# A change to a kernel

A Trainium2 kernel in raw Bass for eight cores. Each change is traced through the code before it is run; then its result is given, and at the end why.

## The inputs

From the reference program:

~~~python
D_MODEL = 1024
BATCH = 8
SEQ = 2048
DEPTH = 4
DEC_BATCH = 128
DEC_SEQ = 4
PAST_LEN = 16384
PAGE_SIZE = 128
W_A = D_MODEL
N_BLK_A = 8
BLK_A = W_A // N_BLK_A
W_B = D_MODEL
CONV_A = 4
CONV_B = 3
LRU_C = 8.0
ALPHA = (2.0 * DEPTH) ** 0.25
BETA = (8.0 * DEPTH) ** -0.25
LN_EPS = 1e-6
N_IN = 2 * W_A + 4 * W_B + 2 * D_MODEL
SPLITS = (W_A, 2 * W_A, 2 * W_A + W_B, 2 * W_A + 2 * W_B, 2 * W_A + 3 * W_B,
          2 * W_A + 4 * W_B, 2 * W_A + 4 * W_B + D_MODEL)
kernel_name = "hybrid_rglru_shortconv_adaln_deepnorm_step"
def setup_inputs(seed: int = 0) -> dict:
    key = jax.random.key(seed)
    ks = jax.random.split(key, 24)
    nrm = jax.random.normal
    f32 = jnp.float32
    a0 = jax.random.uniform(ks[12], (DEPTH, W_A), f32, 0.9, 0.999)
    return {
        "x_prompt": nrm(ks[0], (BATCH, SEQ, D_MODEL), f32),
        "x_sample": nrm(ks[1], (DEC_BATCH, DEC_SEQ, D_MODEL), f32),
        "state_rglru_h": 0.5 * nrm(ks[2], (DEPTH, DEC_BATCH, W_A), f32),
        "state_rglru_conv": nrm(ks[3], (DEPTH, DEC_BATCH, CONV_A - 1, W_A), f32),
        "state_sconv": 0.5 * nrm(ks[4], (DEPTH, DEC_BATCH, CONV_B - 1, W_B), f32),
        "c_prompt": nrm(ks[5], (BATCH, D_MODEL), f32),
        "c_sample": nrm(ks[6], (DEC_BATCH, D_MODEL), f32),
        "w_c": 0.5 * D_MODEL ** -0.5 * nrm(ks[7], (DEPTH, D_MODEL, 3 * D_MODEL), f32),
        "b_c": 0.01 * nrm(ks[8], (DEPTH, 3 * D_MODEL), f32),
        "w_in": D_MODEL ** -0.5 * nrm(ks[9], (DEPTH, D_MODEL, N_IN), f32),
        "conv_a_w": CONV_A ** -0.5 * nrm(ks[10], (DEPTH, CONV_A, W_A), f32),
        "conv_a_b": 0.01 * nrm(ks[11], (DEPTH, W_A), f32),
        "w_r": BLK_A ** -0.5 * nrm(ks[13], (DEPTH, N_BLK_A, BLK_A, BLK_A), f32),
        "b_r": 0.01 * nrm(ks[14], (DEPTH, W_A), f32),
        "w_i": BLK_A ** -0.5 * nrm(ks[15], (DEPTH, N_BLK_A, BLK_A, BLK_A), f32),
        "b_i": 0.01 * nrm(ks[16], (DEPTH, W_A), f32),
        "lru_lambda": jnp.log(a0) - jnp.log1p(-a0),
        "conv_b_w": CONV_B ** -0.5 * nrm(ks[17], (DEPTH, CONV_B, W_B), f32),
        "w_a_out": BETA * W_A ** -0.5 * nrm(ks[18], (DEPTH, W_A, D_MODEL), f32),
        "w_b_out": BETA * W_B ** -0.5 * nrm(ks[19], (DEPTH, W_B, D_MODEL), f32),
        "w_o": BETA * D_MODEL ** -0.5 * nrm(ks[20], (DEPTH, D_MODEL, D_MODEL), f32),
        "ln_g": 1.0 + 0.05 * nrm(ks[21], (DEPTH, D_MODEL), f32),
        "ln_b": 0.01 * nrm(ks[22], (DEPTH, D_MODEL), f32),
    }
~~~

## The kernel

This version passes the check below. Parts that the changes do not touch are left out, as marked.

~~~python
import contextlib
import numpy as np
import concourse.bass as bass
import concourse.mybir as mybir
from concourse.bass_utils import run_bass_kernel_spmd
F32 = mybir.dt.float32
BF16 = mybir.dt.bfloat16
AF = mybir.ActivationFunctionType
ALU = mybir.AluOpType
D = 1024
NCH = 8
DEPTH = 4
NCORES = 8
SEQ = 2048
NSB = 16
ST = 4
ALPHA = (2.0 * DEPTH) ** 0.25
LN_EPS = 1e-6
UNITS_PER_LAYER = 45
TW = 1088
NWB = 6
DMA_US = 3.3
class Buf:
    __slots__ = ("name", "w", "rs", "const", "solo")
    def __init__(self, name, solo=False):
        self.name = name
        self.solo = solo
        self.w = None
        self.rs = []
        self.const = False
class Op:
    __slots__ = ("eng", "fn", "deps", "sem", "val", "inc", "cost", "lat", "tbl", "idx", "start", "finish", "dma", "lock", "xfer")
ENGS = ("pe", "act", "dve", "pool", "sp")
SYNC_LAT = 0.08
TBL_SWITCH = 1.3
WINDOW = 100
PRIO_Q = 0.4
HOLD = 8
class Prog:
    def __init__(self, nc, stack):
        self.nc = nc
        self.stack = stack
        self.q = {e: [] for e in ENGS}
        self.esem = {e: stack.enter_context(nc.semaphore("sem_" + e)) for e in ENGS}
        self.dsem = {}
        self.dcnt = {}
        self.finals = []
        self.nops = 0
    def add(self, eng, fn, reads=(), writes=(), dma=None, cost=0.3, lat=0.0, tbl=0, lock=False, xfer=0.0):
        deps = []
        for b in reads:
            if b.w is not None:
                deps.append(b.w)
            if b.solo:
                deps.extend(r for r in b.rs if r.eng != eng)
        for b in writes:
            if b.w is not None:
                deps.append(b.w)
            deps.extend(b.rs)
        op = Op()
        op.eng = eng
        op.fn = fn
        op.cost = cost
        op.lat = lat
        op.tbl = tbl
        op.idx = self.nops
        self.nops += 1
        op.dma = dma
        op.lock = lock
        op.xfer = xfer
        op.start = None
        op.finish = None
        if dma is None:
            op.sem = self.esem[eng]
            op.val = None
            op.inc = 1
        else:
            if dma not in self.dsem:
                self.dsem[dma] = self.stack.enter_context(self.nc.semaphore("dsem_" + dma))
                self.dcnt[dma] = 0
            self.dcnt[dma] += 16
            op.sem = self.dsem[dma]
            op.val = self.dcnt[dma]
            op.inc = 16
        seen = set()
        dl = []
        for d in deps:
            if id(d) not in seen and d is not op:
                seen.add(id(d))
                dl.append(d)
        op.deps = dl
        for b in reads:
            if not b.const:
                b.rs.append(op)
        for b in writes:
            b.w = op
            b.rs = []
        self.q[eng].append(op)
        return op
# ... lines 100 to 209 left out
            def _(e):
                run("pe", e)
            @block.scalar
            def _(e):
                run("act", e)
            @block.vector
            def _(e):
                run("dve", e)
            @block.gpsimd
            def _(e):
                run("pool", e)
            @block.sync
            def _(e):
                run("sp", e)
def bc_last(ap, n):
    return bass.AP(ap.tensor, ap.offset, [list(x) for x in ap.ap] + [[0, n]])
def build_program():
    nc = bass.Bass("TRN2", target_bir_lowering=False, dynamic_dma_scratch_size=8192)
    with contextlib.ExitStack() as stack:
        _build(nc, stack)
    return nc
def _build(nc, stack):
    P = Prog(nc, stack)
    def dram(name, shape, kind):
        return nc.dram_tensor(name, shape, F32, kind=kind).ap()
# ... lines 235 to 246 left out
    def sb(name, shape, dt=F32):
        return stack.enter_context(nc.sbuf_tensor(name, shape, dt))
    def grid(name):
        return [[Buf(f"{name}{c}_{n}") for n in range(3)] for c in range(NCH)]
    X = sb("X", [128, NCH, TW])
    HN = sb("HN", [128, NCH, SEQ + 64], BF16)
    YA = sb("YA", [128, NCH, TW], BF16)
    YB = sb("YB", [128, NCH, TW], BF16)
    MG = sb("MG", [128, NCH, 576], BF16)
    XB, YAB, YBB, MGB = grid("X"), grid("YA"), grid("YB"), grid("MG")
    HNB = [[Buf(f"HN{c}_{n}") for n in range(5)] for c in range(NCH)]
    WB = [sb(f"WB{i}", [128, 2048], BF16) for i in range(NWB)]
    WBB = [Buf(f"WB{i}") for i in range(NWB)]
    WG = sb("WG", [128, 2048], BF16)
    WGB = Buf("WG")
    PRM = sb("PRM", [128, NCH, 64])
    PRMB = Buf("PRM")
    SST = sb("SST", [128, NCH, 96])
    SSTB = [Buf(f"SST{c}") for c in range(NCH)]
    PST = sb("PST", [128, DEPTH, NCH, 6])
    PSTB = [[Buf(f"PST{l}_{c}") for c in range(NCH)] for l in range(DEPTH)]
    MOD = sb("MOD", [128, 2, 24, 17])
    MODB = [[Buf(f"MOD{l}_{u}") for u in range(12)] for l in range(2)]
    SCTb = sb("SCTb", [128, NCH, 17], BF16)
    SCTB = Buf("SCT")
    SH = sb("SH", [128, DEPTH, NCH])
    S1 = sb("S1", [128, DEPTH, NCH])
    HBR = sb("HBR", [128, DEPTH, NCH])
    HBI = sb("HBI", [128, DEPTH, NCH])
    DERB = Buf("DER")
    IDN = sb("IDN", [128, 128])
    IDNB = Buf("IDN")
    ONES = sb("ONES", [128, 128])
    ONESB = Buf("ONES")
    class Ring:
        def __init__(self, name, n, w, dt=F32):
            t = sb(name, [128, n * w], dt)
            self.t = t
            self.ap = [t[:, i * w:(i + 1) * w] for i in range(n)]
            self.b = [Buf(f"{name}{i}") for i in range(n)]
            self.n = n
            self.k = 0
        def next(self):
            i = self.k
            self.k = (i + 1) % self.n
            return self.ap[i], self.b[i]
    RP = {}
    for nm, n in (("AX", 2), ("TZ", 2), ("BX", 2), ("TBZ", 2), ("XA", 2), ("TR", 2), ("TI", 2), ("A", 2), ("CB", 1),
                  ("TAB", 3)):
        wide = 516 if nm in ("AX", "CB") else 512
        narrow = {"AX": 112, "CB": 96, "TAB": 128}.get(nm, 64)
        RP[nm, "p"] = Ring("P" + nm, n, wide)
        RP[nm, "s"] = Ring("S" + nm, 1 if nm == "TAB" else n, narrow)
    RP["XAb", "p"] = Ring("PXAb", 2, 512, BF16)
    RP["XAb", "s"] = Ring("SXAb", 2, 64, BF16)
    RP["R", "p"] = Ring("PR", 1, 512)
    RP["R", "s"] = Ring("SR", 1, 64)
    RP["G", "s"] = Ring("SG", 2, 64)
    LT = sb("LT", [128, 4 * 512])
    LTA = [LT[:, i * 512:(i + 1) * 512] for i in range(4)]
    LTB = [Buf(f"LT{i}") for i in range(4)]
    lt = {"k": 0, "io": 0}
    def next_lt():
        k = lt["k"]
        lt["k"] = (k + 1) % 4
        return LTA[k], LTB[k]
    def next_io():
        k = lt["io"]
        lt["io"] = 1 - k
        return k, LT[:, k * 1024:(k + 1) * 1024], LTB[2 * k:2 * k + 2]
    STA = sb("STA", [128, 4, 12])
    MV = sb("MV", [128, 4, 2])
    RS = sb("RS", [128, 4, 2])
    STB = [Buf(f"ST{i}") for i in range(2)]
    LNR = sb("LNR", [128, 2, 512])
    LNRB = [Buf(f"LNR{i}") for i in range(2)]
    SQF = sb("SQF", [128, 2, 512])
    SQFB = [Buf(f"SQF{i}") for i in range(2)]
    F32R = mybir.dt.float32r
    AXX = mybir.AxisListType.X
    PS = [stack.enter_context(nc.psum_tensor(f"PS{i}", [128, 1024], F32)) for i in range(4)]
    BANKB = [Buf(f"BANK{i}", True) for i in range(8)]
    psn = {p.name for p in PS}
    def bank(i):
        return PS[i // 2][:, (i % 2) * 512:(i % 2) * 512 + 512]
    state = {"n": 0}
    used = [0, 1, 2, 3]
    held = [0, 0, 0, 0]
    def next_pair(hold=0):
        state["n"] += 1
        n = state["n"]
        k = min((i for i in range(4) if held[i] <= n), key=lambda i: used[i])
        used[k] = n + 4
        held[k] = n + hold
        return k
    def parts(t):
        r = [(t % 2, (t % 2) * 512, 512, "p")]
        if t == 1:
            r.append((2, 1024, 64, "s"))
        return r
    def home(t, kind):
        return (t, t * 512) if kind == "p" else (4, SEQ)
    def spread(base, extra):
        out = []
        for i, x in enumerate(base):
            out += x
            out += extra.get(i, [])
        return out
    NST = 4 * DEPTH
    cast = {}
    for l in range(1, DEPTH):
# ... lines 358 to 362 left out
        for u, w in zip(us, where):
            cast.setdefault(w, []).append(("W", u))
    def step(ex, j, *atoms):
        ex[j] = ex.get(j, []) + list(atoms)
    plan = [("IN",), ("H", 0, 0), ("H", 0, 1)]
    plan += [("M", 0, u) for u in (0, 4, 1, 5, 2, 6, 3, 7)]
    plan += [("HE", 0, 0), ("HE", 0, 1), ("RX",)]
    for s in range(NST + 1):
        a, la = s % 4, s // 4
        b, lb = (s - 1) % 4, (s - 1) // 4
        y, ly = (s - 2) % 4, (s - 2) // 4
        ex = {}
# ... lines 375 to 378 left out
        if s == 0:
            step(ex, 4, ("XS",), ("LN0",))
            pass
        if s == 1:
            for i in range(4):
                step(ex, i + 1, ("M", 0, 8 + i))
        l = la + 1
        if l < DEPTH:
            eight = [("M", l, u) for u in (0, 4, 1, 5, 2, 6, 3, 7)]
# ... lines 388 to 393 left out
            for i, m in enumerate(per.get(a, [])):
                step(ex, i * 5 // 8 if s == 2 else 2 * i + 1, m)
        if s >= 2:
            if ly < DEPTH - 1:
                step(ex, -1, ("LA", y, ly))
                step(ex, 5 if s == 2 else 3, ("LB", y, ly))
            elif y < 2:
                step(ex, -1, ("LN", y, ly))
                step(ex, 5, ("Y", y))
            elif s == NST:
                step(ex, 0, ("E", 2, 0))
                step(ex, 2, ("E", 2, 1))
        if s > 2 and lb == 0:
            step(ex, 6, ("X", b))
        elif s > 2:
            for c in range(NCH):
                step(ex, c, ("XL", b, c))
        if a == 0 and la < DEPTH:
            step(ex, 6, ("SL", la))
        if a == 2:
            step(ex, 6, ("SO", la))
        if a == 0 and s > 0:
            step(ex, 4, ("PO", la - 1))
        if a == 0 and la < DEPTH:
            plan += [("G", a, la)]
        plan += ex.get(-1, [])
        for j in range(NCH):
            if s < NST:
                plan += [("A", a, la, j)]
            if s > 0:
                plan += [("BA", b, lb, j), ("BB", b, lb, j)]
            plan += cast.get((s, j), [])
            plan += ex.get(j, [])
        if s > 0:
            plan += [("P3", b, lb, jj) for jj in range(4)]
    plan += [("E", 3, 0), ("E", 3, 1)]
    xsc_d = nc.dram_tensor("xsc", [4, 128, NCH * 512], F32, kind="Internal").ap()
    XSCB = [[Buf(f"XSC{i}_{c}") for c in range(NCH)] for i in range(4)]
    scr_d = nc.dram_tensor("scr", [DEPTH * UNITS_PER_LAYER, 128, 2048], BF16, kind="Internal").ap()
    SCRB = [Buf(f"SCR{i}") for i in range(DEPTH * UNITS_PER_LAYER)]
    def units_of(at):
        k = at[0]
        if k == "M":
            return [(None, at[1] * 12 + at[2])]
        if k == "A":
            return [(at[1], at[2] * UNITS_PER_LAYER + 1 + 3 * at[3] + i) for i in range(3)]
        if k in ("BA", "BB"):
            return [(at[1], at[2] * UNITS_PER_LAYER + 25 + 2 * at[3] + (k == "BB"))]
        if k == "P3":
            return [(at[1], at[2] * UNITS_PER_LAYER + 41 + at[3])]
        return []
    def load_unit(dst, dstB, key, t, u, reads=()):
        plain = t is not None and (t > 0 or u >= UNITS_PER_LAYER) and u % UNITS_PER_LAYER > 0
        if not plain:
            srcd = wc_d[u] if t is None else wmain_d[u]
            P.add("pool", lambda e: e.dma_start(out=dst[:, :], in_=srcd), reads=reads, writes=[dstB],
                  dma=f"wb{key}", cost=0.6, lat=2.2, xfer=DMA_US)
            if t == 0 and u % UNITS_PER_LAYER > 0:
                P.add("sp", lambda e: e.dma_start(out=scr_d[u], in_=dst[:, :]), reads=[dstB], writes=[SCRB[u]],
                      dma=f"ws{key}", cost=0.4, lat=2.2, xfer=1.56)
        else:
            P.add("sp", lambda e: e.dma_start(out=dst[:, :], in_=scr_d[u]), reads=[SCRB[u]], writes=[dstB],
                  dma=f"wh{key}", cost=0.4, lat=2.2, xfer=1.56)
    casts = []
    def cast_unit(u, after):
        k = len(casts)
        rd = [after] + ([SCRB[casts[k - 8]]] if k >= 8 else [])
        P.add("pool", lambda e: e.dma_start(out=scr_d[u], in_=wmain_d[u]), reads=rd, writes=[SCRB[u]],
              dma=f"pc{k % 8}", cost=0.6, lat=2.2, xfer=DMA_US)
        casts.append(u)
    lastx = {}
    def put_x(t, c):
        n, c0 = t % 2, (t % 2) * 512
        P.add("sp", lambda e: e.dma_start(out=xsc_d[t][:, c * 512:(c + 1) * 512], in_=X[:, c, c0:c0 + 512]),
              reads=[XB[c][n]] + ([XSCB[lastx[c]][c]] if c in lastx else []), writes=[XSCB[t][c]], dma=f"xp{c}",
              cost=0.2, lat=2.2, xfer=0.8)
        lastx[c] = t
    def get_x(t, c):
        n, c0 = t % 2, (t % 2) * 512
        P.add("sp", lambda e: e.dma_start(out=X[:, c, c0:c0 + 512], in_=xsc_d[t][:, c * 512:(c + 1) * 512]),
              reads=[XSCB[t][c]], writes=[XB[c][n]], dma=f"xg{c}", cost=0.2, lat=4.0, xfer=0.8)
    seq = [u for at in plan for u in units_of(at)]
    ws = {"load": 0, "get": 0, "free": 0}
    def ws_pump():
        while ws["load"] < len(seq) and ws["load"] < ws["free"] + NWB:
            j = ws["load"]
            slot = j % NWB
            load_unit(WB[slot], WBB[slot], slot, *seq[j])
            ws["load"] += 1
    def ws_get():
        ws_pump()
        i = ws["get"]
        assert i < ws["load"]
        ws["get"] += 1
        return WB[i % NWB], WBB[i % NWB]
    def ws_release(n=1):
        ws["free"] += n
        ws_pump()
    def fs(ap):
        return ap.free_size()
    def in_ps(ap):
        return ap.tensor.name in psn
    TBL = {AF.Tanh: 1, AF.Exp: 1, AF.Sqrt: 2, AF.Ln: 3}
    def act(out, in_, func, reads, writes, bias=None, scale=None):
        kw = {}
        nap = 0
        if bias is not None:
            kw["bias"] = bias
            nap += 0 if isinstance(bias, float) else 1
        if scale is not None:
            kw["scale"] = scale
            nap += 0 if isinstance(scale, float) else 1
        cost = (0.05 if in_ps(in_) else 0.093) + 0.093 * nap + fs(out) * 0.000833
        return P.add("act", lambda e: e.activation(out=out, in_=in_, func=func, **kw), reads, writes,
                     cost=cost, lat=0.17, tbl=TBL.get(func, 0))
    def ew(eng, fn, out, ins, reads, writes, ptr=False, rate=0.00104):
        n = fs(out)
        sbuf_ins = sum(1 for a in ins if not in_ps(a))
        if eng == "pool":
            cost, lock = 0.1 + n * (0.00217 if len(ins) > 1 else 0.0009), True
        else:
            fast = len(ins) == 1 and sbuf_ins == 1 and rate < 0.001
            cost = 0.068 + n * rate + (0.06 if ptr else 0.0)
            lock = (len(ins) > 1 and sbuf_ins > 1) or fast
        return P.add(eng, fn, reads, writes, cost=cost, lat=0.16, lock=lock)
    def tt(eng, out, in0, in1, op, reads, writes):
        return ew(eng, lambda e: e.tensor_tensor(out=out, in0=in0, in1=in1, op=op), out, [in0, in1], reads, writes)
    def ts(eng, out, in0, s1, op0, reads, writes):
        return ew(eng, lambda e: e.tensor_scalar(out=out, in0=in0, scalar1=s1, scalar2=None, op0=op0), out, [in0],
                  reads, writes, rate=0.00052)
    def stt(out, in0, scalar, in1, op0, op1, reads, writes):
        return ew("dve", lambda e: e.scalar_tensor_tensor(out=out, in0=in0, scalar=scalar, in1=in1, op0=op0, op1=op1),
                  out, [in0, in1], reads, writes, ptr=not isinstance(scalar, float))
    def cp(eng, out, in_, reads, writes):
        if eng == "act":
            return act(out, in_, AF.Copy, reads, writes)
        return ew(eng, lambda e: e.tensor_copy(out=out, in_=in_), out, [in_], reads, writes,
                  rate=0.00104 if in_ps(in_) else 0.00052)
    def mm_group(out, pairs, reads, writes, per=None):
        def fn(e):
            ins = None
            n = len(pairs)
            for i, (l_, r_) in enumerate(pairs):
                ins = e.matmul(out, l_, r_, start=(i == 0), stop=(i == n - 1))
            return ins
        if per is None:
            per = max(0.0285, 0.0025 + fs(out) / 2400.0)
        return P.add("pe", fn, reads, writes, cost=per * len(pairs), lat=0.25)
    def transpose(out, in_, ident, reads, writes):
        return P.add("pe", lambda e: e.transpose(out, in_, ident), reads, writes, cost=0.16, lat=0.25)
    def v4(ap):
        return ap.rearrange("p (c b t) -> p c b t", b=NSB, t=ST)
    def bc_mid(ap, k):
        a = [list(x) for x in ap.ap]
        return bass.AP(ap.tensor, ap.offset, [a[0], [0, k]] + a[1:])
    def v3(ap, inner):
        return ap.rearrange("p (b t) -> p b t", t=inner)
    def rows_T(src_ap, nrows, eng="sp", lat=2.2):
        k, io, iob = next_io()
        P.add(eng, lambda e: e.dma_start(out=io[:nrows, :], in_=src_ap), writes=iob, dma=f"io{k}{eng}", cost=0.1, lat=lat,
              xfer=1.6)
        pr = next_pair()
# ... lines 556 to 560 left out
    def evict_T(pst, bb, nrows, dst, dstb):
        for h in range(2):
            view = pst[:, h * 512:(h + 1) * 512].rearrange("p (c r) -> p c r", r=128)[:, :, 0:nrows]
            cp("act" if h else "dve", dst(4 * h), view, [bb[h]], dstb(4 * h))
    def load_rows(src, r, o, n):
        pst, bb = rows_T(src, r, lat=8.0)
        evict_T(pst, bb, r, lambda c: X[:, c:c + 4, o:o + r], lambda c: [XB[cc][n] for cc in range(c, c + 4)])
    def load_x(t):
        for tb in range(4):
            r0 = t * 512 + tb * 128
            load_rows(xp_d[r0:r0 + 128, :], 128, (t % 2) * 512 + tb * 128, t % 2)
    def load_xs():
        load_rows(xs_d[:, :], 64, 1024, 2)
    def flat(sl):
        return sl.rearrange("p a b -> p (a b)")
    def stats(srcs, h, i, srcB):
        k = 2 * h + i
        for q in range(2):
            P.add("dve", lambda e, q=q: e.bn_stats(out=STA[:, k, 6 * q:6 * q + 6], in_=srcs[q]), [srcB[q]], [STB[h]],
                  cost=0.6, lat=0.16)
        P.add("dve", lambda e: e.bn_aggr(out=MV[:, k, :], in_=STA[:, k, :]), [STB[h]], [STB[h]], cost=0.12, lat=0.16)
    def rstd(h, eps):
        k = 2 * h
        act(RS[:, k:k + 2, 0:1], MV[:, k:k + 2, 1:2], AF.Sqrt, [STB[h]], [STB[h]], bias=float(eps))
        P.add("dve", lambda e: e.reciprocal(out=RS[:, k:k + 2, 0:1], in_=RS[:, k:k + 2, 0:1]), [STB[h]], [STB[h]],
              cost=0.12, lat=0.16)
        stt(RS[:, k:k + 2, 1:2], MV[:, k:k + 2, 0:1], -1.0, RS[:, k:k + 2, 0:1], ALU.mult, ALU.mult, [STB[h]],
            [STB[h]])
    hs = {}
    raw = []
    def raw_x(t, tb, sl, sB):
        pr = next_pair()
        bb = [BANKB[2 * pr], BANKB[2 * pr + 1]]
        for c in range(NCH):
            transpose(PS[pr][:, c * 128:(c + 1) * 128], sl[:, c // 4, (c % 4) * 128:(c % 4) * 128 + 128], IDN[:, :],
                      reads=[sB[c // 4], IDNB], writes=[bb[c // 4]])
        o = t * 512 + tb * 128
        evict_T(PS[pr], bb, 128, lambda c: X[:, c:c + 4, o:o + 128], lambda c: [XB[cc][t] for cc in range(c, c + 4)])
# ... lines 599 to 629 left out
    def entry_evict(t, h, two):
        for q in range(2):
# ... lines 632 to 640 left out
            for cc in range(4):
# ... lines 642 to 645 left out
                src = bank(bk)[:, o:o + 256]
                rd = [BANKB[bk], modb(0, c), modb(0, 8 + c)]
                if cc < 2:
                    act(hn, src, AF.Identity, rd, [HNB[c][t]], bias=MOD[:, 0, c, 0:1], scale=MOD[:, 0, 8 + c, 0:1])
                else:
                    ew("dve", lambda e, hn=hn, src=src, c=c: e.tensor_scalar(
                        out=hn, in0=src, scalar1=MOD[:, 0, 8 + c, 0:1], scalar2=MOD[:, 0, c, 0:1], op0=ALU.mult,
                        op1=ALU.add), hn, [src], rd, [HNB[c][t]], ptr=True)
    ex = {"k": 0}
    exslots = []
    def leave(t, h):
        n, c0 = t % 2, (t % 2) * 512
        l = DEPTH - 1
        if not exslots:
            gt, bt = RP["TZ", "p"], RP["BX", "p"]
            for k, (r, row) in enumerate(((gt, 11), (bt, 12))):
                rowap = prm_d[l * 16 + row:l * 16 + row + 1, :]
                src = bass.AP(rowap.tensor, rowap.offset, [[0, 128], [1, D]])
                P.add("sp", lambda e, r=r, src=src: e.dma_start(out=r.t[:, :], in_=src), writes=r.b, dma=f"gb{k}",
                      cost=0.5, lat=2.2, xfer=1.6)
            for nm in ("XA", "TR", "TI", "A"):
                exslots.append(RP[nm, "p"])
        gt, bt = RP["TZ", "p"], RP["BX", "p"]
        prs = []
        for i in range(2):
            tb = 2 * h + i
            pr = next_pair()
            prs.append(pr)
            for c in range(NCH):
                transpose(PS[pr][:, c * 128:(c + 1) * 128], X[:, c, c0 + tb * 128:c0 + tb * 128 + 128], IDN[:, :],
                          reads=[XB[c][n], IDNB], writes=[BANKB[2 * pr + c // 4]])
            stats([bank(2 * pr + q) for q in range(2)], h, i, [BANKB[2 * pr], BANKB[2 * pr + 1]])
        rstd(h, LN_EPS / (ALPHA * ALPHA))
        for i in range(2):
            tb = 2 * h + i
            pr = prs[i]
            k = ex["k"]
            ex["k"] = (k + 1) % 4
            r = exslots[k]
            o = r.t[:, :]
            act(o, PS[pr][:, :], AF.Identity, [BANKB[2 * pr], BANKB[2 * pr + 1], STB[h]], r.b,
                bias=RS[:, tb, 1:2], scale=RS[:, tb, 0:1])
            tt("dve", o, o, gt.t[:, :], ALU.mult, r.b + gt.b, r.b)
            tt("pool", o, o, bt.t[:, :], ALU.add, r.b + bt.b, r.b)
            r0 = t * 512 + tb * 128
            op = P.add("sp", lambda e, o=o, r0=r0: e.dma_start(out=yp_d[r0:r0 + 128, :], in_=o), reads=r.b,
                       dma=f"ex{k}", cost=0.5, lat=2.2, xfer=1.6)
            P.finals.append(op)
    def load_sst(l):
        pst, bb = rows_T(sst_d[l], 96)
        evict_T(pst, bb, 96, lambda c: SST[:, c:c + 4, :], lambda c: SSTB[c:c + 4])
    def store_rows(nr, src_fn, srcbufs, dst_ap):
        pr = next_pair()
        pst = PS[pr]
        bb = [BANKB[2 * pr], BANKB[2 * pr + 1]]
        for c in range(NCH):
            transpose(pst[:nr, c * 128:(c + 1) * 128], src_fn(c), IDN[:, :], reads=[srcbufs[c], IDNB],
                      writes=[bb[c // 4]])
        k, io, iob = next_io()
        for h in range(2):
            cp("act" if h else "dve", io[:nr, h * 512:(h + 1) * 512], pst[:nr, h * 512:(h + 1) * 512], [bb[h]], [iob[h]])
        op = P.add("sp", lambda e: e.dma_start(out=dst_ap, in_=io[:nr, :]), reads=iob, dma=f"so{k}", cost=0.1, lat=2.2,
                   xfer=1.6)
        P.finals.append(op)
    def store_x(t):
        for (n, c0, W, kind) in parts(t):
            xb = [XB[c][n] for c in range(NCH)]
            if kind == "p":
                for tb in range(4):
# ... lines 715 to 719 left out
    def inputs():
        P.add("sp", lambda e: e.dma_start(out=IDN[:, :], in_=ident_d), writes=[IDNB], dma="misc", cost=0.1, lat=2.2)
        P.add("pool", lambda e: e.memset(ONES[:, :], 1.0 / D), writes=[ONESB])
        P.add("act", lambda e: e.activation(out=ONES[:, :].bitcast(F32R), in_=ONES[:, :], func=AF.Copy),
              [ONESB], [ONESB])
        P.add("pool", lambda e: e.memset(PST[:, :, :, :], 0.0),
              writes=[PSTB[l][c] for l in range(DEPTH) for c in range(NCH)])
        k, io, iob = next_io()
        P.add("sp", lambda e: e.dma_start(out=io[:17, :], in_=cvec_d), writes=iob, dma="cv", cost=0.1, lat=2.2)
        pst, bb = rows_T(prm_d, 64)
        sc_ = SQF[:17, :, :].rearrange("p a b -> p (a b)")
        act(sc_, io[:17, :], AF.Tanh, iob, SQFB, scale=0.5)
        stt(io[:17, :], sc_, 1.0, io[:17, :], ALU.add, ALU.mult, iob + SQFB, iob)
        evict_T(pst, bb, 64, lambda c: PRM[:, c:c + 4, :], lambda c: [PRMB])
        pr_ = next_pair()
        pb_ = [BANKB[2 * pr_]]
        for c in range(NCH):
            transpose(PS[pr_][:, c * 17:(c + 1) * 17], io[:17, c * 128:(c + 1) * 128], IDN[:17, :17],
                      reads=iob + [IDNB], writes=pb_)
        ts("dve", SCTb[:, :, :], PS[pr_][:, 0:136].rearrange("p (c r) -> p c r", r=17), 0.5, ALU.mult, pb_, [SCTB])
        for l in range(DEPTH):
            def prm_col(i):
                return PRM[:, :, l * 16 + i]
            act(S1[:, l, :], prm_col(7), AF.Exp, [PRMB], [DERB], scale=-1.0)
        for l in range(DEPTH):
            act(S1[:, l, :], S1[:, l, :], AF.Ln, [DERB], [DERB], bias=1.0)
        for l in range(DEPTH):
            ts("dve", SH[:, l, :], S1[:, l, :], -4.0, ALU.mult, [DERB], [DERB])
            ts("dve", S1[:, l, :], S1[:, l, :], -8.0, ALU.mult, [DERB], [DERB])
            ts("dve", HBR[:, l, :], PRM[:, :, l * 16 + 5], 0.5, ALU.mult, [PRMB], [DERB])
            ts("dve", HBI[:, l, :], PRM[:, :, l * 16 + 6], 0.5, ALU.mult, [PRMB], [DERB])
            ts("dve", PRM[:, :, l * 16 + 15], PRM[:, :, l * 16 + 15], 0.25 / ALPHA, ALU.mult, [PRMB], [PRMB])
        for b in [PRMB, DERB, IDNB, ONESB, SCTB]:
            b.const = True
    def mod_unit(l, u):
        wb, wbB = ws_get()
        pr = next_pair()
        pb = [BANKB[2 * pr]]
        j0 = 2 * u
        part, cc0 = j0 // 8, j0 % 8
        for h in range(2):
            mm_group(PS[pr][:, h * 17:(h + 1) * 17],
                     [(wb[:, kc * 256 + h * 128:kc * 256 + (h + 1) * 128], SCTb[:, kc, :]) for kc in range(NCH)],
                     reads=[SCTB, wbB], writes=pb)
        ws_release(1)
        acc = PS[pr][:, 0:34].rearrange("p (c r) -> p c r", r=17)
        bias = bc_last(PRM[:, cc0:cc0 + 2, l * 16 + 13 + part], 17)
        dst = MOD[:, l % 2, j0:j0 + 2, :]
        if part == 0:
            tt("dve", dst, acc, bias, ALU.add, pb + [PRMB], [MODB[l % 2][u]])
        elif part == 1:
            stt(dst, acc, 1.0, bias, ALU.add, ALU.add, pb + [PRMB], [MODB[l % 2][u]])
        else:
            stt(dst, acc, 0.25 / ALPHA, bias, ALU.mult, ALU.add, pb + [PRMB], [MODB[l % 2][u]])
    def modb(l, j):
        return MODB[l % 2][j // 2]
    def ln_stats(n, c0, W, kind, eps):
        pr = next_pair(HOLD)
        b1, b2 = 2 * pr, 2 * pr + 1
        ps1 = bank(b1)[:, 0:W]
        ps2 = bank(b2)[:, 0:W]
        ones = ONES[:, :].bitcast(F32R)
        acc, accB = next_lt()
        for c in range(NCH):
            xs_ = X[:, c, c0:c0 + W]
            if c == 1:
                tt("dve", acc, X[:, 0, c0:c0 + W], xs_, ALU.add, [XB[0][n], XB[1][n]], [accB])
            elif c > 1 and c < NCH - 1:
                tt("dve", acc, acc, xs_, ALU.add, [accB, XB[c][n]], [accB])
            k = c % 2
            act(SQF[:, k, :], xs_, AF.Square, [XB[c][n]], [SQFB[k]])
            if k == 1:
                r = (c // 2) % 2
                sq = LNR[:, r, :].bitcast(F32R)
                tt("dve", sq, SQF[:, 0, :], SQF[:, 1, :], ALU.add, SQFB, [LNRB[r]])
                P.add("pe", lambda e, c=c, sq=sq: e.matmul(ps2, ones, sq, start=(c == 1), stop=(c == NCH - 1)),
                      reads=[LNRB[r], ONESB], writes=[BANKB[b2]], cost=0.23, lat=0.25)
        xr = LNR[:, 0, :].bitcast(F32R)
        tt("dve", xr, acc, X[:, NCH - 1, c0:c0 + W], ALU.add, [accB, XB[NCH - 1][n]], [LNRB[0]])
        P.add("pe", lambda e: e.matmul(ps1, ones, xr, start=True, stop=True),
              reads=[LNRB[0], ONESB], writes=[BANKB[b1]], cost=0.23, lat=0.25)
        MM, MMB = RP["G", "s"].next() if kind == "s" else next_lt()
        MM = MM[:, 0:W]
        R, RB = RP["R", kind].next()
# ... lines 804 to 807 left out
        for c in range(NCH):
            xs_ = X[:, c, c0:c0 + W]
            tt("dve", xs_, xs_, ps1, ALU.subtract, [XB[c][n], BANKB[b1]], [XB[c][n]])
        return R, RB
    def ln_s(eps):
        pr = next_pair(1)
        b1, b2 = 2 * pr, 2 * pr + 1
        ps1, ps2 = bank(b1)[:, 0:64], bank(b2)[:, 0:64]
        ones = ONES[:, :].bitcast(F32R)
        xb = [XB[c][2] for c in range(NCH)]
        xs_ = X[:, :, 1024:1088]
        sq = SQF[:, 0, :].rearrange("p (c w) -> p c w", w=64)
        act(sq, xs_, AF.Square, xb, [SQFB[0]])
        for v_, vB, ps, b, k in ((xs_, xb, ps1, b1, 0), (sq, [SQFB[0]], ps2, b2, 1)):
            m1_, m_ = SQF[:, 1, k * 64:k * 64 + 64], LNR[:, k, 0:64].bitcast(F32R)
            P.add("dve", lambda e, m1_=m1_, v_=v_: e.reduce_sum(out=m1_, in_=v_.rearrange("p c w -> p w c"), axis=AXX),
                  vB, [SQFB[1]], cost=0.6, lat=0.16)
            cp("dve", m_, m1_, [SQFB[1]], [LNRB[k]])
            P.add("pe", lambda e, m_=m_, ps=ps: e.matmul(ps, ones, m_, start=True, stop=True), reads=[LNRB[k], ONESB],
                  writes=[BANKB[b]], cost=0.11, lat=0.25)
        MM, MMB = RP["G", "s"].next()
        R, RB = RP["R", "s"].next()
        act(MM, ps1, AF.Square, [BANKB[b1]], [MMB])
        tt("dve", R, ps2, MM, ALU.subtract, [BANKB[b2], MMB], [RB])
        act(R, R, AF.Ln, [RB], [RB], bias=float(eps), scale=1.0)
        act(R, R, AF.Exp, [RB], [RB], scale=-0.5)
        tt("dve", xs_, xs_, bc_mid(ps1, NCH), ALU.subtract, xb + [BANKB[b1]], xb)
        return R, RB, xs_, xb
    def ln_in_s(l):
        R, RB, xs_, xb = ln_s(LN_EPS)
        t, tB = next_lt()
        t3 = t.rearrange("p (c w) -> p c w", w=64)
        tt("dve", t3, xs_, bc_mid(R, NCH), ALU.mult, xb + [RB], [tB])
        tt("dve", v4(t), v4(t), bc_last(MOD[:, l % 2, 8:16, 1:17], ST), ALU.mult,
           [tB] + [modb(l, 8 + c) for c in range(NCH)], [tB])
        hn = HN[:, :, SEQ:SEQ + 64].rearrange("p c (b t) -> p c b t", t=ST)
        tt("dve", hn, v4(t), bc_last(MOD[:, l % 2, 0:8, 1:17], ST), ALU.add,
           [tB] + [modb(l, c) for c in range(NCH)], [HNB[c][4] for c in range(NCH)])
    def ln_out_s(l):
        R, RB, xs_, xb = ln_s(LN_EPS / (ALPHA * ALPHA))
        tt("dve", xs_, xs_, bc_mid(R, NCH), ALU.mult, xb + [RB], xb)
        tt("dve", xs_, xs_, bc_last(PRM[:, :, l * 16 + 11], 64), ALU.mult, xb + [PRMB], xb)
        tt("dve", xs_, xs_, bc_last(PRM[:, :, l * 16 + 12], 64), ALU.add, xb + [PRMB], xb)
    def ln_in(l, t, n, c0, W):
        R, RB = ln_stats(n, c0, W, "p", LN_EPS)
        for c in range(NCH):
            q, qB = next_lt()
            xs_ = X[:, c, c0:c0 + W]
            tt("pool" if c % 2 == 0 else "dve", q, xs_, R, ALU.mult, [XB[c][n], RB], [qB])
            act(HN[:, c, t * 512:t * 512 + 512], q, AF.Identity, [qB, modb(l, c), modb(l, 8 + c)], [HNB[c][t]],
                bias=MOD[:, l % 2, c, 0:1], scale=MOD[:, l % 2, 8 + c, 0:1])
    def ln_out(l, n, c0, W, kind):
        R, RB = ln_stats(n, c0, W, kind, LN_EPS / (ALPHA * ALPHA))
        for c in range(NCH):
            xs_ = X[:, c, c0:c0 + W]
            tt("pool" if (c % 2 == 0 and kind == "p") else "dve", xs_, xs_, R, ALU.mult, [XB[c][n], RB], [XB[c][n]])
            act(xs_, xs_, AF.Identity, [XB[c][n], PRMB], [XB[c][n]],
                bias=PRM[:, c, l * 16 + 12:l * 16 + 13], scale=PRM[:, c, l * 16 + 11:l * 16 + 12])
    def wcol(wb, kc, o):
        return wb[:, kc * 256 + o * 128:kc * 256 + (o + 1) * 128]
    def proj2(wb, wbB, one, two, W):
        pr = next_pair()
        ids = (2 * pr, 2 * pr + 1)
        for o in range(2):
            s_, sB, n, c0 = two if o else one
            mm_group(bank(ids[o])[:, 0:W], [(wcol(wb, kc, o), s_[:, kc, c0:c0 + W]) for kc in range(NCH)],
                     reads=[wbB] + [sB[kc][n] for kc in range(NCH)], writes=[BANKB[ids[o]]])
        return [(bank(i)[:, 0:W], BANKB[i]) for i in ids]
    def p1_stage1(l, c, t, n, c0, W, kind, wA, w1, w2):
        hn, h0_ = home(t, kind)
        hh = (HN, HNB, hn, h0_)
        def sc(idx):
            return PRM[:, c, l * 16 + idx:l * 16 + idx + 1]
        AX, AXB = RP["AX", kind].next()
        TZ, TZB = RP["TZ", kind].next()
        BX, BXB = RP["BX", kind].next()
        TBZ, TBZB = RP["TBZ", kind].next()
        XA, XAB = RP["XA", kind].next()
        TR, TRB = RP["TR", kind].next()
        TI, TIB = RP["TI", kind].next()
        A, AB = RP["A", kind].next()
        CB, CBB = RP["CB", kind].next()
        XAb, XAbB = RP["XAb", kind].next()
        S, SB_ = SST, SSTB[c]
# ... lines 892 to 943 left out
        pr = next_pair()
# ... lines 945 to 954 left out
    def p1_stage2(cx):
        l, c, n, c0, W, kind, (TZ, TZB), (XA, XAB), (TR, TRB), (TI, TIB), (A, AB) = cx
        act(XA, XA, AF.Sqrt, [XAB], [XAB], bias=0.25, scale=-0.25)
# ... lines 958 to 963 left out
        else:
            S, SB_ = SST, SSTB[c]
# ... lines 966 to 979 left out
        for (n, c0, W, kind) in parts(t):
# ... lines 981 to 988 left out
    def mgo(kind):
        return (0, 0) if kind == "p" else (512, 2)
    sq = {}
    def atom_b(t, l, j, second):
        wb, wbB = ws_get()
        y, yB = (YB, YBB) if second else (YA, YAB)
        n, c0, W, kind = parts(t)[0]
        hn, h0_ = home(t, "p")
        (o, oB), (g, gB) = proj2(wb, wbB, (y, yB, n, c0), (HN, HNB, hn, h0_), W)
        T, TB = RP["TAB", kind].next()
        act(T, g, AF.Tanh, [gB], [TB], scale=0.5)
        stt(T, T, 1.0, o, ALU.add, ALU.mult, [TB, oB], [TB])
        if second:
            M, MB = m1.pop(kind)
            m0, ms = mgo(kind)
            tt("dve", MG[:, j, m0:m0 + W], M, T, ALU.add, [MB, TB], [MGB[j][ms]])
        else:
            m1[kind] = (T, TB)
        if t == 1:
            if not second:
                sq["b"] = next_pair(3)
            pr = sq["b"]
            i = int(second)
            for o in range(2):
                s_, sB, k, k0 = (y, yB, 2, 1024) if o == 0 else (HN, HNB, 4, SEQ)
                mm_group(bank(2 * pr + o)[:, i * 64:i * 64 + 64],
                         [(wcol(wb, kc, o), s_[:, kc, k0:k0 + 64]) for kc in range(NCH)],
                         reads=[wbB] + [sB[kc][k] for kc in range(NCH)], writes=[BANKB[2 * pr + o]])
            if second:
                o, g = bank(2 * pr)[:, 0:128], bank(2 * pr + 1)[:, 0:128]
                T, TB = RP["TAB", "s"].next()
                act(T, g, AF.Tanh, [BANKB[2 * pr + 1]], [TB], scale=0.5)
                stt(T, T, 1.0, o, ALU.add, ALU.mult, [TB, BANKB[2 * pr]], [TB])
                tt("dve", MG[:, j, 512:576], T[:, 0:64], T[:, 64:128], ALU.add, [TB], [MGB[j][2]])
        ws_release(1)
    def atom_p3(t, l, jj):
        wo, woB = ws_get()
        n, c0, W, kind = parts(t)[0]
        pr = next_pair()
        for o in range(2):
            j = 2 * jj + o
            po = bank(2 * pr + o)[:, 0:W]
            pB = BANKB[2 * pr + o]
            mm_group(po, [(wcol(wo, kc, o), MG[:, kc, 0:W]) for kc in range(NCH)],
                     reads=[woB] + [MGB[kc][0] for kc in range(NCH)], writes=[pB])
            xs_ = X[:, j, c0:c0 + W]
            stt(xs_, po, MOD[:, l % 2, 16 + j, 0:1], xs_, ALU.mult, ALU.add,
                [pB, modb(l, 16 + j), XB[j][n]], [XB[j][n]])
        if t == 1:
            if jj == 0:
                sq["o"] = next_pair(5)
            pr = sq["o"]
            pB = BANKB[2 * pr]
            for o in range(2):
                mm_group(bank(2 * pr)[:, (2 * jj + o) * 64:(2 * jj + o) * 64 + 64],
                         [(wcol(wo, kc, o), MG[:, kc, 512:576]) for kc in range(NCH)],
                         reads=[woB] + [MGB[kc][2] for kc in range(NCH)], writes=[pB])
            if jj == 3:
                tq, tqB = next_lt()
                xb = [XB[c][2] for c in range(NCH)]
                xs_ = X[:, :, 1024:1088]
                tt("dve", v4(tq), v4(bank(2 * pr)), bc_last(MOD[:, l % 2, 16:24, 1:17], ST), ALU.mult,
                   [pB] + [modb(l, 16 + j) for j in range(NCH)], [tqB])
                tt("dve", xs_, xs_, tq.rearrange("p (c w) -> p c w", w=64), ALU.add, [tqB] + xb, xb)
        ws_release(1)
    def gate_weights(t, l):
        load_unit(WG, WGB, "g", 0, l * UNITS_PER_LAYER)
    lastw = [IDNB]
    for at in plan:
        k = at[0]
        if k == "IN":
            inputs()
        elif k == "W":
            cast_unit(at[1], lastw[0])
        elif k == "XL":
            get_x(at[1], at[2])
        elif k == "X":
            load_x(at[1])
        elif k == "Y":
            store_x(at[1])
        elif k == "M":
            mod_unit(at[1], at[2])
        elif k == "G":
            gate_weights(at[1], at[2])
        elif k == "A":
            atom_a(at[1], at[2], at[3])
            lastw[0] = YBB[at[3]][at[1] % 2]
        elif k == "BA":
            atom_b(at[1], at[2], at[3], False)
        elif k == "BB":
            atom_b(at[1], at[2], at[3], True)
        elif k == "P3":
            atom_p3(at[1], at[2], at[3])
        elif k == "LN0":
            ln_in_s(0)
        elif k == "RX":
            for tb, sl, sB in raw:
                raw_x(0, tb, sl, sB)
        elif k == "XS":
            load_xs()
        elif k == "H":
            entry(at[1], at[2])
        elif k == "HE":
            entry_evict(at[1], at[2], hs[at[1], at[2]])
        elif k == "E":
            leave(at[1], at[2])
        elif k in ("LN", "LA", "LB"):
            for (n, c0, W, kind) in parts(at[1]):
                if kind == "s":
                    if k != "LB":
                        ln_out_s(at[2])
                    if k != "LA" and at[2] < DEPTH - 1:
                        ln_in_s(at[2] + 1)
                    continue
                if k != "LB":
                    ln_out(at[2], n, c0, W, kind)
                if k != "LA" and at[2] < DEPTH - 1:
                    ln_in(at[2] + 1, at[1], n, c0, W)
                    for c_ in range(NCH):
                        put_x(at[1], c_)
        elif k == "SL":
            load_sst(at[1])
        elif k == "SO":
            l_ = at[1]
            store_rows(96, lambda c: SST[:, c, :], SSTB, sso_d[l_])
        elif k == "PO":
            l_ = at[1]
            store_rows(6, lambda c: PST[:, l_, c, :], PSTB[l_], pst_d[l_])
# ... lines 1117 to 1119 left out
def _unit(W, cols):
    sub = W[:, cols]
    return np.ascontiguousarray(sub.reshape(8, 128, 256).transpose(1, 0, 2).reshape(128, 2048))
def _pack_weights(w_c, w_in, w_r, w_i, w_a_out, w_b_out, w_o):
    wmain = np.empty((DEPTH * UNITS_PER_LAYER, 128, 2048), np.float32)
    wc = np.empty((DEPTH * 12, 128, 2048), np.float32)
    ar = np.arange(128)
    for l in range(DEPTH):
        base = l * UNITS_PER_LAYER
        g = np.empty((128, 8, 256), np.float32)
        for c in range(8):
# ... lines 1131 to 1134 left out
        for c in range(8):
            cc = c * 128 + ar
            wmain[k] = _unit(w_in[l], np.concatenate([0 * 1024 + cc, 1 * 1024 + cc])); k += 1
            wmain[k] = _unit(w_in[l], np.concatenate([2 * 1024 + cc, 4 * 1024 + cc])); k += 1
# ... lines 1139 to 1153 left out
_NC_CACHE = {}
def kernel(x_prompt, x_sample, state_rglru_h, state_rglru_conv, state_sconv, c_prompt, c_sample,
# ... lines 1156 to 1196 left out
    R = res.results
# ... lines 1198 to 1208 left out
~~~

## The check

Each version is built for the chip and then run in the instruction-level simulator with its race detector on. The run must end, and the outputs must be finite and agree with the reference within bounds. A version can fail by a data race, a semaphore race, a deadlock, NaN or inf, wrong values, a read of memory that it has not written, or a refusal by the build. The simulator fills memory that was never written with NaN and refuses most reads of bytes that still belong to an earlier tile.

## Change 1, to the kernel above

~~~diff
--- before.py
+++ after.py
@@ -18,7 +18,7 @@
 LN_EPS = 1e-6
 UNITS_PER_LAYER = 45
 TW = 1088
-NWB = 6
+NWB = 7
 DMA_US = 3.3
 class Buf:
     __slots__ = ("name", "w", "rs", "const", "solo")
@@ -292,7 +292,7 @@
             return self.ap[i], self.b[i]
     RP = {}
     for nm, n in (("AX", 2), ("TZ", 2), ("BX", 2), ("TBZ", 2), ("XA", 2), ("TR", 2), ("TI", 2), ("A", 2), ("CB", 1),
-                  ("TAB", 3)):
+                  ("TAB", 2)):
         wide = 516 if nm in ("AX", "CB") else 512
         narrow = {"AX": 112, "CB": 96, "TAB": 128}.get(nm, 64)
         RP[nm, "p"] = Ring("P" + nm, n, wide)
@@ -318,8 +318,8 @@
     MV = sb("MV", [128, 4, 2])
     RS = sb("RS", [128, 4, 2])
     STB = [Buf(f"ST{i}") for i in range(2)]
-    LNR = sb("LNR", [128, 2, 512])
-    LNRB = [Buf(f"LNR{i}") for i in range(2)]
+    LNR = sb("LNR", [128, 1, 512])
+    LNRB = [Buf("LNR0")]
     SQF = sb("SQF", [128, 2, 512])
     SQFB = [Buf(f"SQF{i}") for i in range(2)]
     F32R = mybir.dt.float32r
@@ -406,12 +406,14 @@
         if s > 2 and lb == 0:
             step(ex, 6, ("X", b))
         elif s > 2:
-            for c in range(NCH):
+            for c in range(0, NCH, 2):
                 step(ex, c, ("XL", b, c))
         if a == 0 and la < DEPTH:
             step(ex, 6, ("SL", la))
         if a == 2:
             step(ex, 6, ("SO", la))
+        if s > 0 and s % 4 == 1 and la < DEPTH - 1:
+            step(ex, 0, ("DR", la + 1))
         if a == 0 and s > 0:
             step(ex, 4, ("PO", la - 1))
         if a == 0 and la < DEPTH:
@@ -447,7 +449,7 @@
         if not plain:
             srcd = wc_d[u] if t is None else wmain_d[u]
             P.add("pool", lambda e: e.dma_start(out=dst[:, :], in_=srcd), reads=reads, writes=[dstB],
-                  dma=f"wb{key}", cost=0.6, lat=2.2, xfer=DMA_US)
+                  dma=f"wb{key}", cost=0.6, lat=4.5, xfer=DMA_US)
             if t == 0 and u % UNITS_PER_LAYER > 0:
                 P.add("sp", lambda e: e.dma_start(out=scr_d[u], in_=dst[:, :]), reads=[dstB], writes=[SCRB[u]],
                       dma=f"ws{key}", cost=0.4, lat=2.2, xfer=1.56)
@@ -464,14 +466,18 @@
     lastx = {}
     def put_x(t, c):
         n, c0 = t % 2, (t % 2) * 512
-        P.add("sp", lambda e: e.dma_start(out=xsc_d[t][:, c * 512:(c + 1) * 512], in_=X[:, c, c0:c0 + 512]),
-              reads=[XB[c][n]] + ([XSCB[lastx[c]][c]] if c in lastx else []), writes=[XSCB[t][c]], dma=f"xp{c}",
-              cost=0.2, lat=2.2, xfer=0.8)
+        cc = (c, c + 1)
+        P.add("pool", lambda e: e.dma_start(out=xsc_d[t][:, c * 512:c * 512 + 1024].rearrange("p (c w) -> p c w", w=512),
+                                            in_=X[:, c:c + 2, c0:c0 + 512]),
+              reads=[XB[k][n] for k in cc] + ([XSCB[lastx[c]][c]] if c in lastx else []), writes=[XSCB[t][k] for k in cc],
+              dma=f"xp{c}", cost=0.6, lat=3.0, xfer=1.6)
         lastx[c] = t
     def get_x(t, c):
         n, c0 = t % 2, (t % 2) * 512
-        P.add("sp", lambda e: e.dma_start(out=X[:, c, c0:c0 + 512], in_=xsc_d[t][:, c * 512:(c + 1) * 512]),
-              reads=[XSCB[t][c]], writes=[XB[c][n]], dma=f"xg{c}", cost=0.2, lat=4.0, xfer=0.8)
+        cc = (c, c + 1)
+        P.add("pool", lambda e: e.dma_start(out=X[:, c:c + 2, c0:c0 + 512],
+                                            in_=xsc_d[t][:, c * 512:c * 512 + 1024].rearrange("p (c w) -> p c w", w=512)),
+              reads=[XSCB[t][k] for k in cc], writes=[XB[k][n] for k in cc], dma=f"xg{c}", cost=0.6, lat=4.0, xfer=1.6)
     seq = [u for at in plan for u in units_of(at)]
     ws = {"load": 0, "get": 0, "free": 0}
     def ws_pump():
@@ -743,14 +749,15 @@
             act(S1[:, l, :], prm_col(7), AF.Exp, [PRMB], [DERB], scale=-1.0)
         for l in range(DEPTH):
             act(S1[:, l, :], S1[:, l, :], AF.Ln, [DERB], [DERB], bias=1.0)
-        for l in range(DEPTH):
-            ts("dve", SH[:, l, :], S1[:, l, :], -4.0, ALU.mult, [DERB], [DERB])
-            ts("dve", S1[:, l, :], S1[:, l, :], -8.0, ALU.mult, [DERB], [DERB])
-            ts("dve", HBR[:, l, :], PRM[:, :, l * 16 + 5], 0.5, ALU.mult, [PRMB], [DERB])
-            ts("dve", HBI[:, l, :], PRM[:, :, l * 16 + 6], 0.5, ALU.mult, [PRMB], [DERB])
-            ts("dve", PRM[:, :, l * 16 + 15], PRM[:, :, l * 16 + 15], 0.25 / ALPHA, ALU.mult, [PRMB], [PRMB])
+        derive(0)
         for b in [PRMB, DERB, IDNB, ONESB, SCTB]:
             b.const = True
+    def derive(l):
+        ts("dve", SH[:, l, :], S1[:, l, :], -4.0, ALU.mult, [DERB], [DERB])
+        ts("dve", S1[:, l, :], S1[:, l, :], -8.0, ALU.mult, [DERB], [DERB])
+        ts("dve", HBR[:, l, :], PRM[:, :, l * 16 + 5], 0.5, ALU.mult, [PRMB], [DERB])
+        ts("dve", HBI[:, l, :], PRM[:, :, l * 16 + 6], 0.5, ALU.mult, [PRMB], [DERB])
+        ts("dve", PRM[:, :, l * 16 + 15], PRM[:, :, l * 16 + 15], 0.25 / ALPHA, ALU.mult, [PRMB], [PRMB])
     def mod_unit(l, u):
         wb, wbB = ws_get()
         pr = next_pair()
@@ -789,7 +796,7 @@
             k = c % 2
             act(SQF[:, k, :], xs_, AF.Square, [XB[c][n]], [SQFB[k]])
             if k == 1:
-                r = (c // 2) % 2
+                r = 0
                 sq = LNR[:, r, :].bitcast(F32R)
                 tt("dve", sq, SQF[:, 0, :], SQF[:, 1, :], ALU.add, SQFB, [LNRB[r]])
                 P.add("pe", lambda e, c=c, sq=sq: e.matmul(ps2, ones, sq, start=(c == 1), stop=(c == NCH - 1)),
@@ -819,11 +826,11 @@
         sq = SQF[:, 0, :].rearrange("p (c w) -> p c w", w=64)
         act(sq, xs_, AF.Square, xb, [SQFB[0]])
         for v_, vB, ps, b, k in ((xs_, xb, ps1, b1, 0), (sq, [SQFB[0]], ps2, b2, 1)):
-            m1_, m_ = SQF[:, 1, k * 64:k * 64 + 64], LNR[:, k, 0:64].bitcast(F32R)
+            m1_, m_ = SQF[:, 1, k * 64:k * 64 + 64], LNR[:, 0, k * 64:k * 64 + 64].bitcast(F32R)
             P.add("dve", lambda e, m1_=m1_, v_=v_: e.reduce_sum(out=m1_, in_=v_.rearrange("p c w -> p w c"), axis=AXX),
                   vB, [SQFB[1]], cost=0.6, lat=0.16)
-            cp("dve", m_, m1_, [SQFB[1]], [LNRB[k]])
-            P.add("pe", lambda e, m_=m_, ps=ps: e.matmul(ps, ones, m_, start=True, stop=True), reads=[LNRB[k], ONESB],
+            cp("dve", m_, m1_, [SQFB[1]], [LNRB[0]])
+            P.add("pe", lambda e, m_=m_, ps=ps: e.matmul(ps, ones, m_, start=True, stop=True), reads=[LNRB[0], ONESB],
                   writes=[BANKB[b]], cost=0.11, lat=0.25)
         MM, MMB = RP["G", "s"].next()
         R, RB = RP["R", "s"].next()
@@ -1081,6 +1088,8 @@
             atom_p3(at[1], at[2], at[3])
         elif k == "LN0":
             ln_in_s(0)
+        elif k == "DR":
+            derive(at[1])
         elif k == "RX":
             for tb, sl, sB in raw:
                 raw_x(0, tb, sl, sB)
@@ -1104,7 +1113,7 @@
                     ln_out(at[2], n, c0, W, kind)
                 if k != "LA" and at[2] < DEPTH - 1:
                     ln_in(at[2] + 1, at[1], n, c0, W)
-                    for c_ in range(NCH):
+                    for c_ in range(0, NCH, 2):
                         put_x(at[1], c_)
         elif k == "SL":
             load_sst(at[1])
~~~

### Trace

1. The hunks, in order.
- `NWB` 6 to 7: one more `WB` slot of [128, 2048] bf16, new semaphores `wb6`, `ws6`, `wh6`.
- `TAB` ring 3 to 2 slots, for kind "p".
- `LNR` shrinks to [128, 1, 512] with a single `LNRB[0]`.
- `XL` atoms only for even `c`.
- New atom `DR` at step s with s % 4 == 1, for layer `la + 1`.
- `lat` of the `wb` load 2.2 to 4.5, a scheduling number.
- `put_x` and `get_x` move two chunks per DMA, on the pool queue, semaphores `xp{c}`, `xg{c}`, c even.
- The five `ts` ops move into `derive(l)`; only `derive(0)` runs before `const` is set. Touches `SH`, `S1`, `HBR`, `HBI`, `PRM`, `DERB`, `PRMB`.
- `ln_stats` uses `r = 0`.
- `ln_s` puts both sums in `LNR[:, 0, ...]`.
- Dispatch of `DR`; `put_x` loop steps by 2.

2. Space, per partition. `WB` gains 2048 × 2 = 4096 bytes. `PTAB` loses 512 × 4 = 2048, `LNR` loses 2048. The net change is 0 bytes. Semaphores: three more, eight fewer (`xp`, `xg` for odd c).

3. `TAB` with two slots. At j = 0, `BA` takes slot 0 and keeps it in `m1[kind] = (T, TB)`. `BB` takes slot 1, then `tt("dve", MG[...], M, T, ...)` reads both. At j = 1, `BA` takes slot 0 again; its `act` writes `TB`, and `deps.extend(b.rs)` makes it wait for that add. j = 7 is the same pattern. Could `atom_a` take a `TAB` slot between them? The plan emits `("BA", b, lb, j), ("BB", b, lb, j)` adjacent, so nothing lies between. At most two slots are live.

4. `LNR` with one slot. In `ln_stats`, c = 1 writes `sq`, the matmul (`start=True`) reads `LNRB[0]`. c = 3 writes `LNRB[0]` and depends on that matmul through `rs`; c = 5 and c = 7 likewise, c = 7 with `stop`. `xr` then waits on the c = 7 matmul. In `ln_s`, k = 0 uses columns 0:64 and k = 1 uses 64:128, inside 512 and under one Buf. The printed code has no index 1 of `LNR` left. Whether `entry` uses `LNR` is left out.

5. Paired `put_x` and `get_x`. For c = 6 the DRAM slice is 3072:4096, the end of `NCH * 512`, and `X[:, 6:8, c0:c0 + 512]` is [128, 2, 512] on both sides, fp32 to fp32. Reads and writes name both chunks. Can two DMAs share a semaphore in flight? `put_x` reads `XSCB[lastx[c]][c]`, so it waits for the previous put on `xp{c}`. For `xg0`: the get of tile 0 writes `XB[0][0]`, the next get writes `XB[0][1]` one step later, the same spacing per semaphore as before; the emitted waits are in `run`, left out. Is chunk c + 1 overwritten too early? At s = 5 (b = 0, y = 3, the other half of X): b = 0 uses n = 0, y = 3 uses n = 1. Half n = 0 was last used by tile 2, whose `LB` and puts were emitted at s = 4, j = 3. So every chunk of that half is free in program order, and `rs` holds the put. Each DMA has 128 × 2 runs of 2 KiB.

6. When does `derive` run? s = 1, 5, 9 give `derive(1)`, `derive(2)`, `derive(3)`; s = 13 has la = 3 and is skipped. Each layer is derived once. `ex[0]` at s = 1 holds `DR`, and the later `M` steps are appended by index. At s = 1 `("M", 0, 8 + i)` sit at j = 1 to 4, after `DR`. `A` atoms of layer 1 begin at s = 4. Program order puts the writes before the layer's own readers, provided `per` (left out) places no part-2 unit of layer l earlier.

7. What does `const` remove? `add` has `if not b.const: b.rs.append(op)`, so after `inputs()` no reader of `PRMB` or `DERB` is recorded. Writes still set `b.w = op`. After `derive(1)`, `DERB.w` is the `HBI` op and `PRMB.w` is the `PRM` scaling. Later readers wait on these. The read-after-write chain inside `derive` holds: `SH`, `S1`, `HBR`, `HBI` each write `DERB`, so each depends on the one before, and the `S1` overwrite follows the `SH` read of it. The write-after-read edges against earlier readers are gone.

8. Do earlier unrecorded readers touch the bytes `derive(l)` writes? For `DERB`: it writes `[:, l, :]` of four tensors, elements l × 8 to l × 8 + 7. Earlier readers, layer l − 1 atoms, would read `[:, l - 1, c]`; those lines are in `p1_stage1`, left out. The `Ln` writes of `S1[:, l, :]` precede through the `w` chain. No overlap shows.

9. For `PRM`: `derive(1)` writes column 31 of each chunk, elements 31, 95, 159, up to 479, a strided write. Printed readers before it: `mod_unit(0, u)` for u in 0 to 7 reads `PRM[:, cc0:cc0 + 2, 13 + part]`, columns 13 and 14; for u = 0, elements 13 and 77. `sc(idx)` reads single elements `l * 16 + idx` of layer 0. `ln_out_s` reads columns 11 and 12 plus l × 16. None is element 31 mod 64. The address spans interleave (13..77 encloses 31), the bytes do not. For `derive(2)`, column 47: earlier readers use columns 0 to 31, and layer 2's own column 47 is read by units u = 8 to 11 (`part = j0 // 8 = 2`, index 32 + 13 + 2). If `per` placed those before j = 0 of s = 5 the bias would be unscaled; the visible `eight` covers u = 0 to 7 only, and `per` is keyed from the same a, with steps at `2 * i + 1`, so at a = 1 they come at j ≥ 1. At a = 0 (s = 4) the placement is not printed; unit 8 writes `MOD[:, l % 2, 16:18]`, which `("P3", 3, 0, jj)` at the end of s = 4 still reads for l % 2 = 0, so layer 2's gate units cannot stand in s = 4 in passing code. For layer 1, `MODB[1]` has no such reader at s = 0, and the hidden table decides.

10. Does moving `PRMB.w` lose an older writer? `derive(1)`'s last op reads and writes `PRMB`, so it depends on the previous `w`, the `derive(0)` scaling, which depends on the second `evict_T` copy, which depends on the first. A reader of layer-0 columns after `DR` is therefore still ordered behind the load, transitively.

11. Seven weight slots. `ws_pump` loads unit j into slot j % 7 only while `load < free + 7`; unit 7 enters slot 0 after unit 0 is released, and `writes=[dstB]` waits on its matmuls and on any `ws` store. An `A` atom holds three units, below 7. `SCRB[u]` reads are now emitted one unit earlier. Can a plain load precede the writer of `scr_d[u]`? For layer 0 the writer is a full step (at least 24 units) back. For layers ≥ 1 the writer is `cast_unit`, placed by `where`, left out; a cast emitted after the load would leave `SCRB[u].w` empty and the read ahead of its writer. The printed lines do not show the margin.

12. Weighing. No printed line gives a certain fault. The riskiest new access is the late write of `PRM[:, :, l * 16 + 15]` under a `const` Buf: it has no write-after-read edges, but earlier readers use other columns, and later readers are ordered by `deps.append(b.w)`. Next come the deeper prefetch against the hidden cast placement and any hidden use of `LNR` index 1. The forecast is a pass; a data race is the likeliest alternative.

Verdict before the run: it passes the check (chance of passing: 62 in 100).

### Result

The version failed with a semaphore race.

~~~text
SemaphoreRace: DVE (I-31396) waits for semaphore $153 dsem_xg4 >= 160, which can be met by Pool (I-35646) (incremented it to 160) and also by Pool (I-35890) (incremented it to 176): on hardware the wait may pass after either.
~~~

## Trying a fix

Get 10 on dsem_xg4 brings it to 160, get 11 to 176. XL runs at s = 5 to 16, so these are get_x(1, 4) at s = 14 and get_x(2, 4) at s = 15. They write opposite halves of X. DVE's wait for 160 is likely atom_p3's stt on tile 1, ending s = 14. Get 11 depends on the old put of tile 2 and on the last users of half 0, tile 0's LN and store: neither get 10 nor that stt. Moving get_x from "sp" to "pool" set it off; the old queue's other waits likely ordered the gets by chance. A repair must order each get after its predecessor on the semaphore, as lastx does for put_x. One Buf per semaphore, written by every get, does that for all four.

~~~diff
--- before.py
+++ after.py
@@ -473,4 +473,5 @@
               dma=f"xp{c}", cost=0.6, lat=3.0, xfer=1.6)
         lastx[c] = t
+    XGB = [Buf(f"XG{c}") for c in range(NCH)]
     def get_x(t, c):
         n, c0 = t % 2, (t % 2) * 512
@@ -478,5 +479,6 @@
         P.add("pool", lambda e: e.dma_start(out=X[:, c:c + 2, c0:c0 + 512],
                                             in_=xsc_d[t][:, c * 512:c * 512 + 1024].rearrange("p (c w) -> p c w", w=512)),
-              reads=[XSCB[t][k] for k in cc], writes=[XB[k][n] for k in cc], dma=f"xg{c}", cost=0.6, lat=4.0, xfer=1.6)
+              reads=[XSCB[t][k] for k in cc], writes=[XB[k][n] for k in cc] + [XGB[c]], dma=f"xg{c}", cost=0.6, lat=4.0,
+              xfer=1.6)
     seq = [u for at in plan for u in units_of(at)]
     ws = {"load": 0, "get": 0, "free": 0}
~~~

XGB[c].w makes every get depend on the preceding get of its semaphore, so 176 comes after the increments that the wait for 160 counted. The dependency points backward in program order and closes no cycle; no memory or semaphore is added. cast_unit already chains Pool DMAs this way. What remains is a fault hidden behind this one, such as the left-out cast placement or a changed schedule. A pass is likelier than not. Chance of passing: 80 in 100.

The patched version passed the check.

The pass confirms that ordering the gets on each shared semaphore removes the race; it was not run on a chip. The patch cures it, but a get of a chunk pair to one half of `X` can no longer overlap that pair's previous get to the other. "A repair must order each get after its predecessor on the semaphore" is too strong: order after the wait also suffices. That the change of queue set the race off, and that the old queue's waits ordered the gets, are guesses that rest on left-out lines; no run isolates them.

## Why change 1 failed

For a wait for at least a count, a later increment is safe if it is ordered after the wait, or after the increments that the wait counted. The Trainium skill, "DMA: Bandwidth & Descriptors", gives the reason: each engine posts +1, so two DMAs in flight can fill the count together. On a chip `X` could be read stale if both gets overlap (not run).

Before the change, likely the weight loads on "sp", which wait on matmuls, held each get back.

The trace in hindsight. Step 5 asked the right question and closed it on "the same spacing per semaphore as before; the emitted waits are in `run`, left out". It took one step of distance in the plan for an ordering, and assumed that the move from "sp" to "pool", noted in step 1, left it intact. Its own words show the gap: one get writes `XB[0][0]`, the next `XB[0][1]`. In `add`, `deps` come only from `b.w` and `b.rs`, and `dma` adds none: it picks the semaphore and sets the count. Step 5 also quoted the contrast: `put_x` reads `XSCB[lastx[c]][c]`, and `get_x` has no such read.

Step 12 then left this place out of its ranking and put a data race first among alternatives. The late `PRM` write and `NWB = 7`, which it suspected, did not produce the message; both stay in the patched version, which passed. Step 9's "earlier readers use columns 0 to 31" is also false: `prm_col(7)` in `inputs` reads columns 39 and 55. Neither is column 47, so this had no part in the failure.

To carry over. When a DMA moves to another issuing queue, take each semaphore it shares and look for an order, by dependencies or by an earlier wait on the issuing queue, that puts the next DMA behind the previous one or behind its waiters. Distance in the plan is not such an order.
